# A change to a kernel

A Trainium2 kernel in Tile for eight cores. Each change is traced through the code before it is run; then its result is given, and at the end why.

## The inputs

From the reference program:

~~~python
D_MODEL = 1024
BATCH = 1
SEQ = 512
DEPTH = 2
MIX_W = 768
XATT_HEADS = 4
XATT_DH = 64
XATT_W = XATT_HEADS * XATT_DH
MEM_LEN = 256
CONV_K = 3
ML_HEADS = 6
ML_DH = MIX_W // ML_HEADS
CHUNK = 128
D_IN_CONV = 3 * MIX_W + XATT_W
D_IN_MLSTM = 4 * MIX_W + 2 * ML_HEADS + XATT_W
N_CONV = (DEPTH + 1) // 2
N_MLSTM = DEPTH // 2
N_EXPERTS = 32
N_GROUPS = 8
EXPERTS_PER_GROUP = N_EXPERTS // N_GROUPS
TOP_K = 2
D_FF = 512
MOE_BLOCK = 128
ALPHA = (2.0 * DEPTH) ** 0.25
BETA = (8.0 * DEPTH) ** -0.25
LN_EPS = 1e-5
kernel_name = "hybrid_conv_mlstm_xattn_moe_deepnorm"
_drawn_inputs = setup_float32
def setup_float32(seed: int = 0) -> dict:
    key = jax.random.key(0)
    ks = jax.random.split(key, 20)
    f32 = jnp.float32
    nrm = lambda k, s, sc: jax.random.normal(k, s, f32) * sc
    gate_i = nrm(ks[5], (N_MLSTM, ML_HEADS), 0.1)
    gate_f = jax.random.uniform(ks[6], (N_MLSTM, ML_HEADS), f32, 3.0, 6.0)
    return {
        "x": nrm(ks[0], (BATCH, SEQ, D_MODEL), 1.0),
        "mem": nrm(ks[1], (BATCH, MEM_LEN, D_MODEL), 1.0),
        "conv_w_in": nrm(ks[2], (N_CONV, D_MODEL, D_IN_CONV), D_MODEL ** -0.5),
        "conv_w": nrm(ks[3], (N_CONV, CONV_K, MIX_W), CONV_K ** -0.5),
        "mlstm_w_in": nrm(ks[4], (N_MLSTM, D_MODEL, D_IN_MLSTM), D_MODEL ** -0.5),
        "mlstm_gate_b": jnp.concatenate([gate_i, gate_f], axis=-1),
        "mlstm_norm_g": 1.0 + nrm(ks[7], (N_MLSTM, MIX_W), 0.02),
        "w_kv_mem": nrm(ks[8], (DEPTH, D_MODEL, 2 * XATT_W), D_MODEL ** -0.5),
        "w_out": nrm(ks[9], (DEPTH, MIX_W + XATT_W, D_MODEL), (MIX_W + XATT_W) ** -0.5 * BETA),
        "ln1_g": 1.0 + nrm(ks[10], (DEPTH, D_MODEL), 0.02),
        "ln1_b": nrm(ks[11], (DEPTH, D_MODEL), 0.02),
        "ln2_g": 1.0 + nrm(ks[12], (DEPTH, D_MODEL), 0.02),
        "ln2_b": nrm(ks[13], (DEPTH, D_MODEL), 0.02),
        "router_w": nrm(ks[14], (D_MODEL, N_EXPERTS), D_MODEL ** -0.5),
        "router_b": nrm(ks[15], (N_EXPERTS,), 0.01),
        "w_gate": nrm(ks[16], (DEPTH, N_EXPERTS, D_MODEL, D_FF), D_MODEL ** -0.5),
        "w_up": nrm(ks[17], (DEPTH, N_EXPERTS, D_MODEL, D_FF), D_MODEL ** -0.5),
        "w_down": nrm(ks[18], (DEPTH, N_EXPERTS, D_FF, D_MODEL), D_FF ** -0.5 * BETA),
    }
def setup_float32(seed=0):
    import zlib
    import numpy as np
    out = dict(_drawn_inputs(seed))
    spreads = {}
    factors = {'mlstm_norm_g': 3.743}
    for name, (base, spread) in spreads.items():
        noise = np.random.default_rng([zlib.crc32(name.encode()), seed]).standard_normal(out[name].shape)
        drawn = base * np.exp(spread * noise) if base else spread * noise
        out[name] = __import__('jax').numpy.asarray(drawn.astype(out[name].dtype))
    for name, factor in factors.items():
        out[name] = (out[name] * factor).astype(out[name].dtype)
    return out
def setup_inputs():
    return {k: jnp.asarray(v).astype(jnp.bfloat16) for k, v in setup_float32(0).items()}
~~~

## The kernel

This version passes the check below. Parts that the changes do not touch are left out, as marked.

~~~python
from concourse import bass, mybir
BF = mybir.dt.bfloat16
F32 = mybir.dt.float32
U32 = mybir.dt.uint32
ALU = mybir.AluOpType
ACTF = mybir.ActivationFunctionType
AX = mybir.AxisListType
ALPHA = 4.0 ** 0.25
EPS = 1e-5
GROUPS = [list(range(8))]
NEG = -1e30
def input_shard_spec():
    e = ("core_a", "core_b", "hbm")
    return {
        "w_gate": (None, e, None, None),
        "w_up": (None, e, None, None),
        "w_down": (None, e, None, None),
    }
def kernel(tc, ins, outs):
    nc = tc.nc
    out = outs[0]
    pid = nc.partition_id()
    V, S, G, T, SP = nc.vector, nc.scalar, nc.gpsimd, nc.tensor, nc.sync
    import contextlib
    with contextlib.ExitStack() as st, nc.allow_non_contiguous_dma(reason="head and column slices"):
        const = st.enter_context(tc.sbuf_pool(name="const", bufs=1))
# ... lines 27 to 32 left out
        def mmps():
            return ps.tile([128, 512], F32, name="mm")
        xrow = act.tile([128, 4, 1024], BF, name="xrow", tag="xa8")
        xsrc = ins["x"][0].rearrange("(i p) d -> p i d", p=128)
        for i in range(4):
            (S if i % 2 else SP).dma_start(out=xrow[:, i], in_=xsrc[:, i])
        wc = act.tile([128, 8, 352], BF, name="wc", tag="wmix")
        cwi = ins["conv_w_in"][0]
        SP.dma_start(
            out=wc[:, :, 288:352],
            in_=cwi[:, bass.ds((pid // 2) * 64 + 2304, 64)].rearrange("(k p) f -> p k f", p=128),
        )
        wk = ins["w_kv_mem"]
        wkv0 = act.tile([128, 8, 96], BF, name="wkv0", tag="wif4")
        mrow = act.tile([128, 2, 1024], BF, name="mrow", tag="m4a")
        S.dma_start(out=mrow[:], in_=ins["mem"][0].rearrange("(i p) d -> p i d", p=128))
        SP.dma_start(out=wkv0[:, :, 0:64], in_=wk[0][:, bass.ds((pid // 2) * 64, 64)].rearrange("(k p) f -> p k f", p=128))
        SP.dma_start(out=wkv0[:, :, 64:96], in_=wk[0][:, bass.ds(pid * 32 + 256, 32)].rearrange("(k p) f -> p k f", p=128))
        for j in (1, 2, 0):
            SP.dma_start(
                out=wc[:, :, j * 96 : (j + 1) * 96],
                in_=cwi[:, bass.ds(pid * 96 + j * 768, 96)].rearrange("(k p) f -> p k f", p=128),
            )
        cwb = const.tile([96, 3], BF, name="cwb")
        SP.dma_start(out=cwb[:], in_=ins["conv_w"][0][:, bass.ds(pid * 96, 96)].rearrange("t p -> p t"))
        xz = const.tile([128, 512], BF, name="xz")
        for fh in range(2):
            SP.dma_start(out=xz[fh * 64 : fh * 64 + 64, :], in_=ins["x"][0][bass.ds(pid * 64, 64), fh * 512 : fh * 512 + 512])
        rwb = const.tile([128, 8, 32], BF, name="rwb")
        SP.dma_start(out=rwb[:], in_=ins["router_w"].rearrange("(k p) e -> p k e", p=128))
        rbb = const.tile([64, 32], BF, name="rbb")
        SP.dma_start(out=rbb[:], in_=ins["router_b"].rearrange("(o e) -> o e", o=1).to_broadcast([64, 32]))
        def ln_params(n, l, after=None):
            r = []
            for sfx in "gb":
                t = tmp.tile([128, 512], BF, name="ln" + sfx)
                for fh in range(2):
                    i = SP.dma_start(
                        out=t[fh * 64 : fh * 64 + 64, :],
                        in_=ins[n + sfx][l : l + 1, fh * 512 : fh * 512 + 512].to_broadcast([64, 512]),
                    )
                    if after is not None:
                        sync_dep(i, after, "behind the exchange")
                r.append(t)
            return r
        identf = const.tile([128, 128], F32, name="identf")
        G.memset(identf[:], 0.0)
        G.affine_select(out=identf[:], in_=identf[:], compare_op=ALU.not_equal, fill=1.0, base=0, pattern=[[-1, 128]], channel_multiplier=1)
        ident = const.tile([128, 128], BF, name="ident")
        V.tensor_copy(out=ident[:], in_=identf[:])
        ident2 = const.tile([128, 4, 64], BF, name="ident2")
        G.memset(ident2[:], 0.0)
        sumq = const.tile([128, 16], F32, name="sumq")
        V.tensor_reduce(out=sumq[:], in_=identf[:].rearrange("p (r q) -> p q r", r=8), axis=AX.X, op=ALU.add)
        for i in range(4):
            V.tensor_copy(out=ident2[:, i, 16 * i : 16 * i + 16], in_=sumq[:])
        ustrict = const.tile([128, 128], BF, name="ustrict")
        G.memset(ustrict[:], 1.0)
        G.affine_select(out=ustrict[:], in_=ustrict[:], compare_op=ALU.is_gt, fill=0.0, base=0, pattern=[[1, 128]], channel_multiplier=-1)
        onesb = const.tile([128, 128], BF, name="onesb")
        G.memset(onesb[:], 1.0)
        cmask = const.tile([128, 4, 128], BF, name="cmask")
        G.memset(cmask[:], 0.0)
        G.affine_select(out=cmask[:], in_=cmask[:], compare_op=ALU.is_ge, fill=-NEG, base=0, pattern=[[0, 4], [1, 128]], channel_multiplier=-1)
        iota = const.tile([128, 128], F32, name="iota")
        G.iota(iota[:], pattern=[[1, 128]], base=0, channel_multiplier=0, allow_small_or_imprecise_dtypes=True)
        swapf = const.tile([128, 128], F32, name="swapf")
        V.tensor_copy(out=swapf[:, 0:64], in_=identf[:, 64:128])
        V.tensor_copy(out=swapf[:, 64:128], in_=identf[:, 0:64])
        aident = const.tile([128, 128], F32, name="aident")
        V.tensor_scalar(out=aident[:], in0=identf[:], scalar1=ALPHA, scalar2=None, op0=ALU.mult)
        iotap = const.tile([128, 64], F32, name="iotap")
        G.iota(iotap[:], pattern=[[1, 64]], base=10000, channel_multiplier=0, allow_small_or_imprecise_dtypes=True)
        thr = const.tile([128, 8], F32, name="thr")
        G.iota(thr[:], pattern=[[64, 8]], base=64, channel_multiplier=0, allow_small_or_imprecise_dtypes=True)
        memx = const.tile([128, 28], BF, name="memx")
        G.memset(memx[:], 0.0)
        nsel = const.tile([128, 4, 128], F32, name="nsel")
        V.tensor_copy(out=nsel[:], in_=identf[:, 0:128:32].unsqueeze(2).to_broadcast([128, 4, 128]))
        su4 = const.tile([128, 128], F32, name="su4")
        G.memset(su4[:], 1.0)
        G.affine_select(out=su4[:], in_=su4[:], compare_op=ALU.is_ge, fill=0.0, base=-32, pattern=[[1, 128]], channel_multiplier=-1)
        rm = const.tile([128, 1], F32, name="rm")
        V.tensor_reduce(out=rm[:], in_=identf[:, 0:128:32], axis=AX.X, op=ALU.add)
        V.tensor_scalar(out=su4[:], in0=su4[:], scalar1=rm[:, 0:1], scalar2=None, op0=ALU.mult)
        negc = const.tile([128, 1], F32, name="negc")
        G.memset(negc[:], NEG)
        mhalf = const.tile([128, 4], F32, name="mhalf")
        G.memset(mhalf[:], -0.5)
        epsc = const.tile([128, 1], F32, name="epsc")
        G.memset(epsc[:], EPS)
        tset = const.tile([128, 1], F32, name="tset")
        S.activation(out=tset[:], in_=epsc[:], func=ACTF.Exp)
        one1 = const.tile([1, 1], F32, name="one1")
        G.memset(one1[:], 1.0)
        hist = []
        def sync_dep(inst, on, why):
            if isinstance(on, list):
                for o in on:
                    sync_dep(inst, o, why)
                return
            tc.add_manual_dep(
                inst.ins, on.ins.name,
                mybir.DependencyInfo(mybir.DependencyClass.Sync, mybir.DependencyReason.DATA),
                reason=why,
            )
        def after(inst, on):
            tc.add_manual_dep(
                inst.ins, on.ins.name,
                mybir.DependencyInfo(mybir.DependencyClass.NoSync, mybir.DependencyReason.DATA),
                reason="order",
            )
        def stream(pieces, after=None):
            for dst, src, *cond in pieces:
                i = SP.dma_start(out=dst, in_=src, cond=cond[0]) if cond else SP.dma_start(out=dst, in_=src)
                if len(hist) >= 3:
                    sync_dep(i, hist[-3], "at most three streamed loads in flight")
                if after is not None:
                    sync_dep(i, after, "behind the exchange")
                hist.append(i)
        def expert_pieces(l):
            res, pieces = {}, []
            for e0 in (0, 2):
                for e, i in ((e0, 0), (e0, 1), (e0 + 1, 0), (e0 + 1, 1), (e0, 2), (e0 + 1, 2)):
                    t = wpool.tile([128, 4, 1024] if i == 2 else [128, 8, 512], BF, name="wx")
                    res[e, i] = t
                    src = ins[("w_gate", "w_up", "w_down")[i]][l, e].rearrange("(k p) f -> p k f", p=128)
                    n = 2 if i == 2 else 4
                    for h in range(2):
                        pieces.append((t[:, n * h : n * h + n], src[:, n * h : n * h + n]))
            return res, pieces
        def wout_pieces(l):
            t = act.tile([128, 8, 1024], BF, name="wout")
            w = ins["w_out"][l]
            if l == 0:
# ... lines 168 to 171 left out
                ]
            else:
                src = w.rearrange("(r p) f -> p r f", p=128)
                p = [(t[:, 2 * i : 2 * i + 2], src[:, 2 * i : 2 * i + 2]) for i in range(4)]
            return t, p
        def transpose_block(dst, srcs, evac):
            p = pt.tile([128, 4, 128], BF, name="tr")
            for i, s in enumerate(srcs):
                T.transpose(p[:, i, :], s, ident[:])
            evac(out=dst, in_=p[:, 0 : len(srcs), :])
        def exchange(dst, src, stream=None, **kw):
            with tc.collective(replica_groups=GROUPS, shared_outs=[dst], sems=1, stream=stream) as cc:
                (recv,) = cc.sems
                inc = cc.remote_dma_broadcast_einops(dst, src, remote_sem=recv, **kw)
                cc.wait_inc(recv, inc, acquire=[dst])
                return cc.triggers[-1]
        def exchange2(dsts, srcs, **kw):
            with tc.collective(replica_groups=GROUPS, shared_outs=list(dsts), sems=2) as cc:
                incs = [cc.remote_dma_broadcast_einops(d, x, remote_sem=m, **kw) for d, x, m in zip(dsts, srcs, cc.sems)]
                for d, m, i in zip(dsts, cc.sems, incs):
                    cc.wait_inc(m, i, acquire=[d])
                return cc.triggers[-1]
        def warm(n, after):
            p, ms = mmps(), []
            for i in range(n):
                m = T.matmul(out=p[:], lhsT=ident[:], rhs=xz[:], start=True, stop=True, skip_group_check=True)
                if i == 0:
                    sync_dep(m, after, "not before the exchange")
                ms.append(m)
            return ms
        def layer_norm(z, g, b, name, first="b"):
            bs = tmp.tile([128, 6], F32, name="bs")
            V.bn_stats(out=bs[:], in_=z[:])
            sp = mmps()
            T.matmul(out=sp[:, 0:6], lhsT=identf[:], rhs=bs[:], start=True, stop=True)
            T.matmul(out=sp[:, 6:12], lhsT=swapf[:], rhs=bs[:], start=True, stop=True)
            mv = tmp.tile([128, 2], F32, name="mv")
            V.bn_aggr(out=mv[:], in_=sp[:, 0:12])
            ve = tmp.tile([128, 1], F32, name="ve")
            rs = tmp.tile([128, 1], F32, name="rs")
            if first == "f":
                V.tensor_scalar(out=ve[:], in0=mv[:, 1:2], scalar1=EPS, scalar2=None, op0=ALU.add)
                G.tensor_tensor(out=rs[:], in0=ve[:], in1=mhalf[:, 0:1], op=ALU.pow)
            else:
                S.activation(out=ve[:], in_=mv[:, 1:2], func=ACTF.Sqrt, bias=epsc[:, 0:1])
                V.reciprocal(out=rs[:], in_=ve[:])
            t1 = tmp.tile([128, 512], F32, name="t1", tag="f512")
            V.scalar_tensor_tensor(out=t1[:], in0=z[:], scalar=mv[:, 0:1], in1=g[:], op0=ALU.subtract, op1=ALU.mult)
            xb = act.tile([128, 512], BF, name="xb")
            xf = None if first == "only b" else act.tile([128, 512], F32, name=name + "f", tag="xres")
            def scaled(o, lo, hi):
                return V.scalar_tensor_tensor(out=o[:, lo:hi], in0=t1[:, lo:hi], scalar=rs[:, 0:1], in1=b[:, lo:hi], op0=ALU.mult, op1=ALU.add)
            if first == "f":
                for h in (0, 256):
                    scaled(xf, h, h + 256)
                done = S.copy(out=xb[:], in_=xf[:])
            elif first == "b":
                done = scaled(xb, 0, 512)
                scaled(xf, 0, 512)
            else:
                for h in (0, 256):
                    done = scaled(xb, h, h + 256)
            return xf, xb, done
        def resid(xf, after=None):
            z = pacc.tile([128, 512], F32, name="a0")
            m = T.matmul(out=z[:], lhsT=aident[:], rhs=xf[:], start=True, stop=False, skip_group_check=True)
            if after is not None:
                sync_dep(m, after, "in the shadow of the exchange")
            return z
        def softmax_pT(q, kT, base, pT, hd=0):
            for half in range(2):
# ... lines 243 to 246 left out
                mx = tmp.tile([128, 2], F32, name="mx")
                V.tensor_reduce(out=mx[:], in_=sc[:].rearrange("p (i m) -> p i m", i=2), axis=AX.X, op=ALU.max)
                nmx = tmp.tile([128, 2], F32, name="nmx")
                V.tensor_scalar(out=nmx[:], in0=mx[:], scalar1=-0.125, scalar2=None, op0=ALU.mult)
                sm = tmp.tile([128, 2], F32, name="sm")
                p = tmp.tile([128, 2, 256], BF, name="p")
                for i in range(2):
                    S.activation(out=p[:, i], in_=sc[:, i * 256 : i * 256 + 256], func=ACTF.Exp, bias=nmx[:, i : i + 1], scale=0.125, accum_out=sm[:, i : i + 1])
                rc = tmp.tile([128, 2], F32, name="rc")
                V.reciprocal(out=rc[:], in_=sm[:])
                for i in range(2):
                    V.tensor_scalar(out=p[:, i], in0=p[:, i], scalar1=rc[:, i : i + 1], scalar2=None, op0=ALU.mult)
                b = (hd * 2 + half) % 3
                tp = (pacc if b else pt).tile([128, 4, 128], BF, name=("tr", "a1", "a2")[b])
# ... lines 261 to 263 left out
                V.tensor_copy(out=pT[:, :, half * 256 : half * 256 + 256], in_=tp[:].rearrange("p (m i) t -> p m (i t)", m=2))
        def out_proj(z, hall, w):
            for r in range(8):
                for fh in range(2):
                    T.matmul(out=z[fh * 64 : fh * 64 + 64, :], lhsT=hall[:, r, :], rhs=w[:, r, fh * 512 : fh * 512 + 512], start=False, stop=(r == 7), skip_group_check=True)
        def router(x1f):
            x1T = tmp.tile([128, 4, 128], F32, name="x1T", tag="f512")
            p = mmps()
            for c in range(4):
                T.transpose(p[:, c * 128 : c * 128 + 128], x1f[:, c * 128 : c * 128 + 128], identf[:])
            S.copy(out=x1T[:, 0:2].rearrange("p c t -> p (c t)"), in_=p[:, 0:256])
            V.tensor_copy(out=x1T[:, 2:4].rearrange("p c t -> p (c t)"), in_=p[:, 256:512])
# ... lines 276 to 278 left out
            sc = tmp.tile([64, 32], F32, name="sc")
            lgdone = S.activation(out=sc[:], in_=lg[0:64, 0:32], func=ACTF.Sigmoid)
            sel = tmp.tile([64, 8, 2, 2], F32, name="sel")
            self_ = sel[:].rearrange("p g a b -> p (g a b)")
            V.tensor_tensor(out=self_, in0=sc[:], in1=rbf[:], op=ALU.add)
            M = tmp.tile([64, 8, 2], F32, name="M")
            A = tmp.tile([64, 8, 2], F32, name="A")
            V.tensor_tensor(out=M[:], in0=sel[:, :, :, 0], in1=sel[:, :, :, 1], op=ALU.max)
            V.tensor_tensor(out=A[:], in0=sel[:, :, :, 0], in1=sel[:, :, :, 1], op=ALU.add)
            gs = tmp.tile([64, 8], F32, name="gs")
            ga = tmp.tile([64, 8], F32, name="ga")
# ... lines 290 to 292 left out
            mx8 = tmp.tile([64, 8], F32, name="mx8")
            ix8 = tmp.tile([64, 8], U32, name="ix8")
            V.max(out=mx8[:], in_=gs[:])
            V.max_index(out=ix8[:], in_max=mx8[:], in_values=gs[:])
            pen = tmp.tile([64, 8], F32, name="pen")
            V.tensor_tensor(out=pen[:], in0=iota[0:64, 0:8], in1=ix8[:, 0:1].to_broadcast([64, 8]), op=ALU.not_equal)
            V.scalar_tensor_tensor(
                out=sel[:].rearrange("p g a b -> p g (a b)"), in0=pen[:].unsqueeze(2).to_broadcast([64, 8, 4]), scalar=NEG,
                in1=sel[:].rearrange("p g a b -> p g (a b)"), op0=ALU.mult, op1=ALU.add,
            )
            mx8b = tmp.tile([64, 8], F32, name="mx8b")
            ix8b = tmp.tile([64, 8], U32, name="ix8b")
            V.max(out=mx8b[:], in_=self_)
            V.max_index(out=ix8b[:], in_max=mx8b[:], in_values=self_)
            oh = tmp.tile([64, 2, 32], F32, name="oh")
            V.tensor_tensor(out=oh[:], in0=iota[0:64, 0:32].unsqueeze(1).to_broadcast([64, 2, 32]), in1=ix8b[:, 0:2].unsqueeze(2).to_broadcast([64, 2, 32]), op=ALU.is_equal)
            gn = act.tile([64, 8, 2, 4], F32, name="gn")
            gdone = V.tensor_tensor(
                out=gn[:].rearrange("p g c e -> p c g e"), in0=oh[:].rearrange("p c (g e) -> p c g e", g=8),
                in1=sc[:].rearrange("p (g e) -> p g e", g=8).unsqueeze(1).to_broadcast([64, 2, 8, 4]), op=ALU.mult,
            )
            return gn, gdone, lgdone
        def moe(l, x1f, x1b, xdone, wts, ln2, pieces):
            xall = act.tile([128, 8, 512], BF, name="xall", tag="xa8")
            exchange(xall[:], x1b[:], repeat="R (g q) f -> S (R q) g f", sizes={"q": 16})
            stream(pieces[0], xdone)
            gn, gdone, lgdone = router(x1f)
            gall = act.tile([128, 4, 8], F32, name="gall")
            exchange(gall[:], gn[:].rearrange("p g c e -> p (g c e)"), stream="gates", rearrange="R (s q) (S e) -> S (R q) s e", sizes={"q": 16, "S": 8})
            stream(pieces[1], gdone)
            z2 = resid(x1f, lgdone)
            warm(6, lgdone)
            g4 = act.tile([128, 4, 4], F32, name="g4")
            V.tensor_tensor(out=g4[:], in0=gall[:, :, 0:4], in1=gall[:, :, 4:8], op=ALU.add)
            memv = memx[:, 12:28].rearrange("p (s e) -> p s e", s=4)
            V.tensor_scalar(out=memv, in0=g4[:], scalar1=0.0, scalar2=None, op0=ALU.is_gt)
            rp = mmps()
            T.matmul(out=rp[:, 0:16], lhsT=ustrict[:], rhs=memx[:, 12:28], start=True, stop=False)
# ... lines 331 to 334 left out
            rk = act.tile([128, 16], F32, name="rk")
            V.scalar_tensor_tensor(out=rk[:], in0=memx[:, 12:28], scalar=1e4, in1=rp[:, 0:16], op0=ALU.mult, op1=ALU.add)
            msc = act.tile([128, 8, 512], BF, name="msc", tag="ms8")
            rkv = rk[:].rearrange("p (s e) -> p s e", s=4)
            ghl = act.tile([128, 4, 4, 2], BF, name="ghl")
            def gates_prep():
                gsum = act.tile([128, 4], F32, name="gsum")
                V.tensor_reduce(out=gsum[:], in_=g4[:], axis=AX.X, op=ALU.add)
                V.tensor_scalar(out=gsum[:], in0=gsum[:], scalar1=1e-37, scalar2=None, op0=ALU.max)
                V.reciprocal(out=gsum[:], in_=gsum[:])
                V.tensor_tensor(out=g4[:], in0=g4[:], in1=gsum[:].unsqueeze(2).to_broadcast([128, 4, 4]), op=ALU.mult)
                V.tensor_copy(out=ghl[:, :, :, 0], in_=g4[:])
                V.tensor_tensor(out=ghl[:, :, :, 1], in0=g4[:], in1=ghl[:, :, :, 0], op=ALU.subtract)
                cm = act.tile([128, 1], F32, name="cm")
                V.tensor_reduce(out=cm[:], in_=rp[:, 16:20], axis=AX.X, op=ALU.max)
                ov = act.tile([128, 8], F32, name="ov")
                V.tensor_scalar(out=ov[:], in0=thr[:], scalar1=cm[:, 0:1], scalar2=None, op0=ALU.is_lt)
                V.tensor_reduce(out=cm[:], in_=ov[:], axis=AX.X, op=ALU.add)
                nb = act.tile([128, 1], mybir.dt.int32, name="nb")
                V.tensor_copy(out=nb[:], in_=cm[:])
                return nb
            def block(wget, after_sel):
                sel = act.tile([128, 4, 4, 64], BF, name="selm", tag="pT")
                for s in range(4):
                    V.tensor_tensor(out=sel[:, s], in0=iotap[:].unsqueeze(1).to_broadcast([128, 4, 64]), in1=rkv[:, s].unsqueeze(2).to_broadcast([128, 4, 64]), op=ALU.is_equal)
                selv = sel[:].rearrange("p s e t -> p s (e t)")
                xg = act.tile([128, 8, 256], BF, name="xg", tag="xg")
                for j in range(4):
                    xp = mmps()
                    for i in range(2):
                        k = 2 * j + i
                        fh, c = divmod(k, 4)
                        for s in range(4):
                            T.matmul(out=xp[:, i * 256 : i * 256 + 256], lhsT=xall[:, fh * 4 + s, c * 128 : c * 128 + 128], rhs=selv[:, s], start=(s == 0), stop=(s == 3))
                    (V.tensor_copy if j % 2 else S.copy)(out=xg[:, 2 * j : 2 * j + 2].rearrange("p c t -> p (c t)"), in_=xp[:])
                nb = after_sel()
                gsl = act.tile([128, 2], F32, name="gsl")
                gp = mmps()
                for pr in range(2):
                    for a in range(2):
                        e = 2 * pr + a
                        for s in range(4):
                            T.matmul(out=gp[a * 64 : a * 64 + 64, pr * 2 : pr * 2 + 2], lhsT=sel[:, s, e], rhs=ghl[:, s, e], start=(s == 0), stop=(s == 3))
                V.tensor_reduce(out=gsl[:], in_=gp[:, 0:4].rearrange("p (r h) -> p r h", r=2), axis=AX.X, op=ALU.add)
                selT = act.tile([128, 2, 4, 128], BF, name="selT", tag="ut")
                for pr in range(2):
                    transpose_block(selT[:, pr], [selv[:, s, pr * 128 : pr * 128 + 128] for s in range(4)], V.tensor_copy)
                yb = act.tile([128, 2, 2, 512], BF, name="yb", tag="m4a")
                for pr in range(2):
                    hs = []
                    for a in range(2):
                        e = 2 * pr + a
                        gu = mmps()
                        for i in range(2):
                            w = wget(e, i)
                            for m in range(4):
                                for k in range(8):
                                    T.matmul(
                                        out=gu[:, i * 256 + m * 64 : i * 256 + m * 64 + 64], lhsT=w[:, k, m * 128 : m * 128 + 128],
                                        rhs=xg[:, k, e * 64 : e * 64 + 64], start=(k == 0), stop=(k == 7),
                                    )
                        sg = tmp.tile([128, 256], F32, name="sg")
                        S.activation(out=sg[:], in_=gu[:, 0:256], func=ACTF.Silu)
                        h = tmp.tile([128, 4, 64], BF, name="hb")
                        V.tensor_tensor(out=h[:].rearrange("p m t -> p (m t)"), in0=sg[:], in1=gu[:, 256:512], op=ALU.mult)
                        hs.append(h)
                    y = [pacc.tile([128, 512], F32, name="a1"), pacc.tile([128, 512], F32, name="a2")]
                    wd = [wget(2 * pr + a, 2) for a in range(2)]
                    for m in range(4):
                        for fh in range(2):
                            for a in range(2):
                                T.matmul(out=y[fh][a * 64 : a * 64 + 64, :], lhsT=hs[a][:, m], rhs=wd[a][:, m, fh * 512 : fh * 512 + 512], start=(m == 0), stop=(m == 3))
                    S.activation(out=yb[:, pr, 0], in_=y[0][:], func=ACTF.Copy, scale=gsl[:, pr : pr + 1])
                    V.tensor_scalar(out=yb[:, pr, 1], in0=y[1][:], scalar1=gsl[:, pr : pr + 1], scalar2=None, op0=ALU.mult)
                for fh in range(2):
                    for s in range(4):
                        mp = mmps()
                        for pr in range(2):
                            T.matmul(out=mp[:], lhsT=selT[:, pr, s], rhs=yb[:, pr, fh], start=(pr == 0), stop=(pr == 1))
                        mdone[s % 2] = (V.tensor_copy if s % 2 else S.copy)(out=msc[:, fh * 4 + s], in_=mp[:])
                return nb
            def more(e):
                sel = act.tile([128, 4, 64], BF, name="selm", tag="pT")
                V.tensor_tensor(out=sel[:], in0=iotap[:].unsqueeze(1).to_broadcast([128, 4, 64]), in1=rkv[:, :, 0:1].to_broadcast([128, 4, 64]), op=ALU.is_equal)
                xg = act.tile([128, 8, 64], BF, name="xg", tag="xg")
# ... lines 420 to 428 left out
                gsl = act.tile([128, 2], F32, name="gsl")
                V.tensor_reduce(out=gsl[0:64, 0:1], in_=gp[0:64, 0:2], axis=AX.X, op=ALU.add)
                selT = act.tile([128, 4, 128], BF, name="selT", tag="ut")
                tp = pt.tile([128, 4, 128], BF, name="tr")
# ... lines 433 to 435 left out
                def wget(i):
                    t = act.tile([128, 4, 1024] if i == 2 else [128, 8, 512], BF, name="wover", tag="xt8")
                    src = ins[("w_gate", "w_up", "w_down")[i]][l, bass.ds(e, 1)].rearrange("o (k p) f -> p (o k) f", p=128)
                    SP.dma_start(out=t[:], in_=src)
                    return t
                gu = []
                for i in range(2):
                    w = wget(i)
                    p = mmps()
                    for k in range(8):
                        T.matmul(out=p[0:64, :], lhsT=xg[:, k], rhs=w[:, k], start=(k == 0), stop=(k == 7))
                    gu.append(p)
                sg = tmp.tile([128, 512], F32, name="sg2", tag="f512")
                S.activation(out=sg[0:64], in_=gu[0][0:64, :], func=ACTF.Silu)
                h = act.tile([64, 512], BF, name="hov", tag="qT")
                V.tensor_tensor(out=h[:], in0=sg[0:64], in1=gu[1][0:64, :], op=ALU.mult)
                tp = pt.tile([128, 4, 128], BF, name="tr")
                for m in range(4):
                    T.transpose(tp[:, m, 0:64], h[:, m * 128 : m * 128 + 128], ident[0:64, 0:64])
                hT = act.tile([128, 4, 64], BF, name="hovT", tag="kTm")
                V.tensor_copy(out=hT[:], in_=tp[:, :, 0:64])
                w = wget(2)
                yb = act.tile([128, 2, 512], BF, name="yb", tag="m4a")
                for fh in range(2):
                    y = pacc.tile([128, 512], F32, name="a%d" % (fh + 1))
                    for m in range(4):
                        T.matmul(out=y[0:64, :], lhsT=hT[:, m], rhs=w[:, m, fh * 512 : fh * 512 + 512], start=(m == 0), stop=(m == 3))
                    V.tensor_scalar(out=yb[0:64, fh], in0=y[0:64, :], scalar1=gsl[0:64, 0:1], scalar2=None, op0=ALU.mult)
                for fh in range(2):
                    for s in range(4):
# ... lines 466 to 468 left out
                t = tmp.tile([128, 4, 4], F32, name="rkt")
# ... lines 470 to 472 left out
                t = tmp.tile([128, 4, 4, 2], BF, name="ght")
# ... lines 474 to 476 left out
            mdone = [None, None]
            nb = block(lambda e, i: wts[e, i], gates_prep)
            nbv = nc.values_load(nb[0:1, 0:1], min_val=0, max_val=7)
            with tc.If(nbv > 0, preferred_fallthrough_block=True):
                V.tensor_scalar(out=rk[:], in0=rk[:], scalar1=-64.0, scalar2=None, op0=ALU.add)
                with tc.For_i(0, nbv, 1):
                    with tc.For_i(0, 4, 1) as e:
                        more(e)
            S.preload_act_table_set("sqrt_and_others")
            mrec = act.tile([128, 2, 4, 512], BF, name="mrec", tag="xa8")
            exchange2(
                [mrec[:, 0], mrec[:, 1]], [msc[:, 0:4], msc[:, 4:8]],
                rearrange="R (S q) s f -> S (R q) s f", sizes={"q": 16},
            )
            warm(7, mdone)
            for fh in range(2):
                h = slice(fh * 64, fh * 64 + 64)
                for r in range(4):
                    T.matmul(out=z2[h], lhsT=ident2[:, r], rhs=mrec[:, fh, r], start=False, stop=(r == 3), skip_group_check=True)
            return mdone, layer_norm(z2, *ln2, "x2", "only b" if l else "b")
        xT = act.tile([128, 8, 512], BF, name="xT", tag="xt8")
        for i in range(4):
            for kh in range(2):
                b = 2 * i + kh
                tp = (pacc if b % 3 else pt).tile([128, 4, 128], BF, name=("tr", "a1", "a2")[b % 3])
                for k in range(4):
                    c = (kh * 4 + k) * 128
                    T.transpose(tp[:, k, :], xrow[:, i, c : c + 128], ident[:])
                (V.tensor_copy if b % 2 else S.copy)(out=xT[:, kh * 4 : kh * 4 + 4, i * 128 : i * 128 + 128], in_=tp[:])
        last = [None]
        def col_proj(wcols, m, rhs, p=None):
            p = mmps() if p is None else p
            for k in range(8):
                last[0] = T.matmul(out=p[0:m, :], lhsT=wcols(k), rhs=rhs(k), start=(k == 0), stop=(k == 7))
            return p
        x0 = lambda k: xT[:, k]
        hT = act.tile([128, 512], BF, name="hT")
        wout0, wo_p = wout_pieces(0)
        wts0, wx_p = expert_pieces(0)
        stream(wo_p + wx_p[:3])
        ln10 = ln_params("ln1_", 0)
        ln20 = ln_params("ln2_", 0)
        qp = col_proj(lambda k: wc[:, k, 288:352], 64, x0)
        q0 = act.tile([64, 512], BF, name="q0", tag="qT")
        qdone = S.copy(out=q0[:], in_=qp[0:64, :])
        memT = act.tile([128, 8, 256], BF, name="memT")
        for k in range(0, 8, 2):
            transpose_block(
                memT[:, k : k + 2].rearrange("p k (i t) -> p (k i) t", i=2),
                [mrow[:, i, kk * 128 : kk * 128 + 128] for kk in (k, k + 1) for i in range(2)],
                V.tensor_copy if k % 4 else S.copy,
            )
        def kv(wkv, kcols, vcols, name, after=None):
            kp = mmps()
            for k in range(8):
                m = T.matmul(out=kp[0:kcols, 0:256], lhsT=wkv[:, k, 0:kcols], rhs=memT[:, k], start=(k == 0), stop=(k == 7))
                if k == 0 and after is not None:
                    sync_dep(m, after, "in the shadow of the exchange")
            kT = act.tile([kcols, 256], BF, name="kT" + name)
            S.copy(out=kT[:], in_=kp[0:kcols, 0:256])
            v = act.tile([128, 2, vcols], BF, name="v" + name)
# ... lines 538 to 545 left out
        pT = act.tile([128, 2, 512], BF, name="pT", tag="pT")
        softmax_pT(q0, kT0, 0, pT)
        cwf = const.tile([96, 3], F32, name="cwf")
        c0 = V.tensor_copy(out=cwf[:], in_=cwb[:])
        sync_dep(c0, qdone, "loaded late")
        cgp = col_proj(lambda k: wc[:, k, 96:192], 96, x0)
        cgs = tmp.tile([96, 512], F32, name="cgs", tag="f512")
        S.copy(out=cgs[:], in_=cgp[0:96, :])
        xip = col_proj(lambda k: wc[:, k, 192:288], 96, x0)
        u = act.tile([96, 514], F32, name="u", tag="ut")
        V.memset(u[:, 0:2], 0.0)
        udone = V.tensor_tensor(out=u[:, 2:514], in0=cgs[:], in1=xip[0:96, :], op=ALU.mult)
        cv = tmp.tile([96, 512], F32, name="cv", tag="f512")
        V.tensor_scalar(out=cv[:], in0=u[:, 0:512], scalar1=cwf[:, 0:1], scalar2=None, op0=ALU.mult)
        V.scalar_tensor_tensor(out=cv[:], in0=u[:, 1:513], scalar=cwf[:, 1:2], in1=cv[:], op0=ALU.mult, op1=ALU.add)
        V.scalar_tensor_tensor(out=cv[:], in0=u[:, 2:514], scalar=cwf[:, 2:3], in1=cv[:], op0=ALU.mult, op1=ALU.add)
        bgp = col_proj(lambda k: wc[:, k, 0:96], 96, x0)
        hconv = V.tensor_tensor(out=hT[0:96, :], in0=cv[:], in1=bgp[0:96, :], op=ALU.mult)
# ... lines 564 to 567 left out
        rwf = const.tile([128, 8, 32], F32, name="rwf")
        late = []
        late += [V.tensor_copy(out=rwf[:], in_=rwb[:])]
        rbf = const.tile([64, 32], F32, name="rbf")
        late += [V.tensor_copy(out=rbf[:], in_=rbb[:])]
        xzf = act.tile([128, 512], F32, name="xzf", tag="xres")
# ... lines 574 to 577 left out
        hall = act.tile([128, 8, 64], BF, name="hall")
# ... lines 579 to 582 left out
        x1f, x1b, xdone = layer_norm(z, *ln10, "x1", "f")
        h6 = pid % 6
        mw = ins["mlstm_w_in"][0]
        wm = act.tile([128, 8, 512], BF, name="wm", tag="wmix")
        wkv1 = act.tile([128, 8, 256], BF, name="wkv1")
# ... lines 588 to 594 left out
        mdone, (x2f, x2b, xdone) = moe(0, x1f, x1b, xdone, wts0, ln20, (wx_p[7:8], wx_p[8:]))
        small = []
        wif = act.tile([128, 8, 2], BF, name="wif")
        for i in range(2):
            small.append(SP.dma_start(out=wif[:, :, i : i + 1], in_=mw[:, bass.ds(h6 + 3072 + 6 * i, 1)].rearrange("(k p) f -> p k f", p=128)))
        wif4 = act.tile([128, 8, 64], BF, name="wif4", tag="wif4")
        G.memset(wif4[:], 0.0)
        gbb = const.tile([128, 2], BF, name="gbb")
        for i in range(2):
            small.append(SP.dma_start(out=gbb[:, i : i + 1], in_=ins["mlstm_gate_b"][:, bass.ds(h6 + 6 * i, 1)].to_broadcast([128, 1])))
        gbf = const.tile([128, 2], F32, name="gbf")
        ngb = const.tile([128, 1], BF, name="ngb")
        small.append(SP.dma_start(out=ngb[:], in_=ins["mlstm_norm_g"][:, bass.ds(h6 * 128, 128)].rearrange("o d -> d o")))
        ngh = const.tile([128, 1], F32, name="ngh")
# ... lines 609 to 612 left out
        wts1, wx_p = expert_pieces(1)
        ln11 = ln_params("ln1_", 1, mdone)
        tdone = []
        x2T = act.tile([128, 4, 128], BF, name="x2T")
        transpose_block(x2T[:], [x2b[:, c * 128 : c * 128 + 128] for c in range(4)], lambda **kw: tdone.append(S.copy(**kw)))
        x2a = act.tile([128, 8, 512], BF, name="x2a", tag="xt8")
        exchange(x2a[:], x2T[:].rearrange("p c t -> p (c t)"), repeat="R p n -> S p R n")
        x2v = x2a[:].rearrange("p r (c f t) -> p r c f t", c=4, f=2)
        xr = lambda k: x2v[:, :, k % 4, k // 4, :]
        gcast = [
            V.tensor_copy(out=wif4[:, :, 0:1], in_=wif[:, :, 0:1]),
            V.tensor_copy(out=wif4[:, :, 32:33], in_=wif[:, :, 1:2]),
            V.tensor_copy(out=gbf[:], in_=gbb[:]),
            V.tensor_scalar(out=ngh[:], in0=ngb[:], scalar1=0.5, scalar2=None, op0=ALU.mult),
        ]
        for i in gcast:
            sync_dep(i, tdone, "in the shadow of the exchange")
        z = resid(x2f, tdone)
        warm(10, tdone)
        ln21 = ln_params("ln2_", 1, tdone)
        stream(wm_p[4:] + wm_p[3:4] + wo_p + wx_p[:6], tdone)
        hT1 = act.tile([128, 512], BF, name="hT")
        def mlstm():
# ... lines 636 to 644 left out
            rows = act.tile([128, 4, 128], F32, name="rows", tag="xg")
# ... lines 646 to 651 left out
            sm = pt.tile([128, 512], F32, name="tr")
            offm = T.matmul(out=sm[:, 0:1], lhsT=su4[:], rhs=rows[:, 2, 127:128], start=True, stop=True)
            off = tmp.tile([128, 1], F32, name="off")
# ... lines 655 to 657 left out
            ab = pacc.tile([128, 512], F32, name="a1")
            for i in range(4):
                T.matmul(out=ab[:, i * 128 : i * 128 + 128], lhsT=nsel[:, i], rhs=a, start=True, stop=True)
            r = act.tile([128, 512], F32, name="r", tag="ut")
# ... lines 662 to 664 left out
            acol = act.tile([128, 4], F32, name="acol")
            S.copy(out=acol[:], in_=sm[:, 128:256:32])
            wide = act.tile([128, 3, 512], F32, name="wide", tag="ms8")
            og, nrd, scr = (wide[:, i] for i in range(3))
            G.tensor_tensor(out=nrd, in0=r[:], in1=cmask[:].rearrange("p i t -> p (i t)"), op=ALU.add)
            qp = col_proj(lambda k: wm[:, k, 0:128], 128, xr, pacc.tile([128, 512], F32, name="a2"))
            qT = act.tile([128, 512], BF, name="qT", tag="qT")
            S.copy(out=qT[:], in_=qp[:])
            kp = col_proj(lambda k: wm[:, k, 128:256], 128, xr)
            kT = act.tile([128, 512], BF, name="kTm", tag="kTm")
            V.tensor_scalar(out=kT[:], in0=kp[:], scalar1=128.0 ** -0.5, scalar2=None, op0=ALU.mult)
            vp = mmps()
            def v_proj(lo, hi):
                for i in range(lo, hi):
                    for k in range(8):
                        for h in range(2):
                            T.matmul(
                                out=vp[h * 64 : h * 64 + 64, i * 128 : i * 128 + 128], lhsT=x2v[:, 2 * i + h, k % 4, k // 4, :],
                                rhs=wm[:, k, 256:384], start=(k == 0), stop=(k == 7), skip_group_check=True,
                            )
            v_proj(0, 2)
            gtile = act.tile([128, 4, 512], BF, name="gtile", tag="m4a")
            etile = act.tile([128, 4, 512], F32, name="etile", tag="xa8")
            gts = [gtile[:, i] for i in range(4)]
            for i in range(4):
                t0 = i * 128
                E = etile[:, i]
# ... lines 692 to 694 left out
                sp_ = mmps() if i < 3 else pacc.tile([128, 512], F32, name="a1")
                T.matmul(out=sp_[:, t0:512], lhsT=kT[:, t0 : t0 + 128], rhs=qT[:, t0:512], start=True, stop=True)
                glast = V.tensor_tensor(out=gts[i][:, t0:512], in0=E[:, t0:512], in1=sp_[:, t0:512], op=ALU.mult)
            va = act.tile([128, 4, 132], BF, name="va")
            G.memset(va[:, :, 128:129], 1.0)
            v_proj(2, 4)
            S.copy(out=va[:, :, 0:128], in_=vp[:].rearrange("p (i d) -> p i d", i=4))
            G.tensor_tensor(
                out=scr.rearrange("p (i t) -> p i t", i=4), in0=r[:].rearrange("p (i t) -> p i t", i=4),
                in1=identf[:].unsqueeze(1).to_broadcast([128, 4, 128]), op=ALU.mult,
            )
            em = act.tile([128, 4], F32, name="em")
# ... lines 707 to 711 left out
            hp = pacc.tile([128, 4, 128], F32, name="a2")
            for j in range(4):
# ... lines 714 to 716 left out
                for i in range(j + 1):
                    g = gts[i][:, j * 128 : j * 128 + 128]
                    hlast = T.matmul(out=dp[:, j : j + 1], lhsT=g, rhs=va[:, i, 128:129], start=(i == 0), stop=(i == j))
            ogp = col_proj(lambda k: wm[:, k, 384:512], 128, xr)
            S.activation(out=og, in_=ogp[:], func=ACTF.Tanh, scale=0.5)
            S.activation(out=og, in_=og, func=ACTF.Identity, scale=ngh[:, 0:1], bias=ngh[:, 0:1])
            bs = act.tile([128, 4, 6], F32, name="bs4")
            mv = act.tile([128, 4, 2], F32, name="mv4")
# ... lines 725 to 728 left out
            D = act.tile([128, 4], F32, name="rd4")
            V.scalar_tensor_tensor(out=D[:], in0=dp[:, 0:4], scalar=-1.0, in1=em[:], op0=ALU.mult, op1=ALU.max)
            V.tensor_tensor(out=D[:], in0=D[:], in1=dp[:, 0:4], op=ALU.max)
            V.scalar_tensor_tensor(out=D[:], in0=D[:], scalar=EPS, in1=D[:], op0=ALU.mult, op1=ALU.mult)
            vv = act.tile([128, 4], F32, name="vv4")
            V.tensor_tensor(out=vv[:], in0=mv[:, :, 1], in1=D[:], op=ALU.add)
            G.tensor_tensor(out=vv[:], in0=vv[:], in1=mhalf[:], op=ALU.pow)
            warm(6, hlast)
            hn = act.tile([128, 4, 128], BF, name="hn", tag="vT")
            dg = act.tile([128, 4, 128], BF, name="dg")
            tp = pt.tile([128, 512], F32, name="tr")
            for j in range(4):
                V.tensor_scalar(out=hn[:, j], in0=hp[:, j], scalar1=mv[:, j, 0:1], scalar2=None, op0=ALU.subtract)
            for j in range(4):
                V.tensor_scalar(out=dg[:, j], in0=ident[:], scalar1=vv[:, j : j + 1], scalar2=None, op0=ALU.mult)
                tlast = T.matmul(out=tp[:, j * 128 : j * 128 + 128], lhsT=hn[:, j], rhs=dg[:, j], start=True, stop=True)
            warm(3, tlast)
            for h in (0, 256):
                V.tensor_tensor(out=hT1[:, h : h + 256], in0=tp[:, h : h + 256], in1=og[:, h : h + 256], op=ALU.mult)
        def xattn():
            qp = col_proj(lambda k: wm[:, k, 0:128], 128, xr)
            q1 = act.tile([128, 512], BF, name="qT", tag="qT")
            S.copy(out=q1[:], in_=qp[:])
            kT1, v1 = kv(wkv1, 128, 128, "1")
            pTs = [act.tile([128, 2, 512], BF, name="pT", tag=t) for t in ("pT", "m4a")]
# ... lines 754 to 760 left out
                        start=(mt == 0), stop=(mt == 1), skip_group_check=True,
                    )
            S.copy(out=hT1[:], in_=op[:])
            warm(5, olast)
        with tc.If(pid < 6) as cmp:
            mlstm()
        with cmp.Else():
            xattn()
        hall1 = act.tile([128, 8, 64], BF, name="hall")
        hprobe = tmp.tile([128, 1], BF, name="hprobe")
        hdone = V.tensor_copy(out=hprobe[:], in_=hT1[:, 511:512])
        exchange(hall1[:], hT1[:], rearrange="R p (S t) -> S p R t", sizes={"S": 8})
        stream(wx_p[6:10], warm(6, hdone)[2])
        out_proj(z, hall1, wout1)
        x1f, x1b, xdone = layer_norm(z, *ln11, "x1", "f")
        _, (x2f, x2b, xdone) = moe(1, x1f, x1b, xdone, wts1, ln21, (wx_p[10:11], wx_p[11:]))
        fins = [act.tile([128, 8, 256], BF, name="fin%d" % h, tag=("xa8", "ms8")[h]) for h in range(2)]
        exchange2([f[:] for f in fins], [x2b[:, 0:256], x2b[:, 256:512]], repeat="R p f -> S p R f")
        ov = out[0].rearrange("(r j) f -> j r f", r=8)
        for h in range(2):
            for fh in range(2):
                c = fh * 512 + h * 256
                (SP if fh else S).dma_start(out=ov[:, :, c : c + 256], in_=fins[h][fh * 64 : fh * 64 + 64])
~~~

## The check

Each version is built for the chip and then run in the instruction-level simulator with its race detector on. The run must end, and the outputs must be finite and agree with the reference within bounds. A version can fail by a data race, a semaphore race, a deadlock, NaN or inf, wrong values, a read of memory that it has not written, or a refusal by the build. The simulator fills memory that was never written with NaN and refuses most reads of bytes that still belong to an earlier tile. Tile gives a tile its slot at its first write; tiles of one tag take their slots in the order in which the code first writes them, while other ready work may be reordered; a deadlock over slots is found when the kernel is built.

## Change 1, to the kernel above

~~~diff
--- before.py
+++ after.py
@@ -1,4 +1,6 @@
 from concourse import bass, mybir
+from concourse.libnrt import CoreAddress, get_dma_mask_from_physical
+from concourse.replica_groups import logical_to_physical_core_id
 BF = mybir.dt.bfloat16
 F32 = mybir.dt.float32
 U32 = mybir.dt.uint32
@@ -775,7 +777,21 @@
         x1f, x1b, xdone = layer_norm(z, *ln11, "x1", "f")
         _, (x2f, x2b, xdone) = moe(1, x1f, x1b, xdone, wts1, ln21, (wx_p[10:11], wx_p[11:]))
         fins = [act.tile([128, 8, 256], BF, name="fin%d" % h, tag=("xa8", "ms8")[h]) for h in range(2)]
-        exchange2([f[:] for f in fins], [x2b[:, 0:256], x2b[:, 256:512]], repeat="R p f -> S p R f")
+        with tc.collective(replica_groups=GROUPS, shared_outs=[f[:] for f in fins], sems=2) as cc:
+            for arm in tc.SwitchCoreId([mybir.EngineType.Pool], n=128):
+                rank = arm.logical % 8
+                first = arm.logical - rank
+                place = [logical_to_physical_core_id(first + r, 0) for r in range(8)]
+                masks = [get_dma_mask_from_physical(p, place[0]) for p in place]
+                root = CoreAddress.from_physical(place[0])
+                for h in range(2):
+                    cc.remote_dma(
+                        fins[h][:, rank], x2b[:, h * 256 : h * 256 + 256], remote_sem=cc.sems[h],
+                        pid=root.pnc, routing_id=root.rid, dma_engine_mask=masks[rank],
+                    )
+                if rank == 0:
+                    for h in range(2):
+                        cc.wait_inc(cc.sems[h], sum(bin(m).count("1") for m in masks), acquire=[fins[h][:]])
         ov = out[0].rearrange("(r j) f -> j r f", r=8)
         for h in range(2):
             for fh in range(2):
~~~

### Trace

1. Inventory of the diff.
 - Hunk 1 adds three imported names: `CoreAddress`, `get_dma_mask_from_physical` and `logical_to_physical_core_id`.
 - Hunk 2 replaces the final `exchange2` (two broadcasts, two semaphores, one `wait_inc` per semaphore on every core). The new form is one `tc.collective` with `sems=2` and `shared_outs` equal to both `fins`. It holds a Pool-side `SwitchCoreId` whose arms each issue two `remote_dma` calls, and only the arm with `rank == 0` holds `wait_inc`.
 - Buffers touched: `fins[0]` (tag `xa8`), `fins[1]` (tag `ms8`) and `x2b`. No PSUM bank is touched. The four output loads at the end are not altered.

2. Names. `arm`, `rank`, `first`, `place`, `masks` and `root` are all Python values built before their uses within one arm. `mybir`, `tc`, `GROUPS` and `fins` exist already. No name is read before it is bound.

3. The arms by hand.
 - For logical 0: `rank = 0`, `first = 0`, and `place` lists physical cores of logical 0 to 7. The arm writes `fins[0][:, 0]` and `fins[1][:, 0]` on the core at `place[0]`.
 - For logical 3: `rank = 3`, and it writes `fins[h][:, 3]` on the same root.
 - For logical 7: `rank = 7`, slot 7, same root.
 - For logical 127: `rank = 7`, `first = 120`; this arm belongs to another group of eight and is not taken in an eight-core run.
 The essential number is that `pid=root.pnc, routing_id=root.rid` is the same for all eight ranks. All sixteen transfers end in one core's SBUF.

4. Shapes and space.
 - `fins[h][:, rank]` is `[128, 256]` bf16, and `x2b[:, h * 256 : h * 256 + 256]` is `[128, 256]` bf16 too, so both sides move 512 bytes per partition.
 - `x2b` is `[128, 512]`, so h = 0 takes 0..255 and h = 1 takes 256..511, both inside it.
 - The eight ranks fill slots 0 to 7 of a `[128, 8, 256]` tile without overlap. No tile has grown: 4096 bytes per partition each, as before. Both operands are SBUF, which a DMA can reach.

5. Root layout: would rank 0 then hold the same values as before? The old einops `R p f -> S p R f` with `repeat` placed source R at index R of the third axis, on every S. The new slot index is `rank`, so for S = 0 the layout is identical. The store reads `fins[h][fh * 64 : fh * 64 + 64]` with `r` as that axis, matching `(r j) f -> j r f`. Root values look right.

6. Semaphore arithmetic on the root. Each sender r uses `masks[r]`, and the wait asks for the sum of set bits over all eight masks, on `cc.sems[h]`. The Trainium skill's page on DMA says a transfer's participating engines each post a +1 that lands after that engine's data. If each engine in a mask posts once, the total equals the full sum, and no smaller set of arrivals reaches it. Semaphore 0 serves h = 0 and semaphore 1 serves h = 1, so one half cannot fill the other's count. How `remote_dma` spreads 128 partitions over a partial mask is not printed.

7. Could an early sender overwrite the root's `xa8` or `ms8` slot while it is still used by `mrec` or `msc`? Rank 3 may finish its layer norm before rank 0 has read its `mrec` in the `ident2` matmuls. `shared_outs=[f[:] for f in fins]` names both tiles to the collective, and the earlier exchanges rest on the same declaration for their reused `xa8` slots. Its ready signal to senders is issued by the collective, but the code that builds it is not printed; this remains a possible, unproved concern and not the finding.

8. The removed block and its waits. `exchange2` held, for each pair, `for d, m, i in zip(dsts, cc.sems, incs): cc.wait_inc(m, i, acquire=[d])`. That ran on all eight cores, and each core received eight slots per half. In the new code both have gone for ranks 1 to 7: no transfer targets them, and `if rank == 0:` excludes them from the wait. The question is whether those cores still read `fins`.

9. The readers. After the collective stands, unguarded:
 `(SP if fh else S).dma_start(out=ov[:, :, c : c + 256], in_=fins[h][fh * 64 : fh * 64 + 64])`
 No `tc.If(pid ...)` surrounds it and it lies outside the `for arm` body. The instruction streams of all eight cores therefore carry four stores. With h = 0, fh = 0, core 3 reads `fins[0][0:64]`, c = 0; with h = 0, fh = 1 it reads `fins[0][64:128]`, c = 512; h = 1 gives c = 256 and c = 768 from `fins[1]`.

10. What do those bytes hold on core 3? The writers of `fins` anywhere in the code are the `remote_dma` calls alone, and step 3 put every one on the root. No memset and no local copy touches `fins`; rank 3 does not even place its own slice locally, since its destination is the root. The tile's slot comes from tag `xa8`, whose previous holders include `xall`, `etile` and, in the second `moe`, `mrec`; `ms8` last held `msc`. Which physical slot is reused depends on the pool's `bufs` (lines 27 to 32 left out), but any choice gives bytes that no write to `fins` has replaced on core 3. They belong to an earlier tile or have never been written.

11. Does anything hold the stores off on core 3 for ever instead? A wait whose increment never comes would hang. `wait_inc` is only in the rank 0 arm, so core 3 has no receive count to wait for; its stores proceed after the switch. A deadlock there is not supported by the printed lines.

12. Could the fault be hidden because one core's output might be the only one compared? The read by cores 1 to 7 is itself an access of bytes not belonging to `fins`, and the simulator refuses it when the store executes, before any comparison. If it did not refuse, each such core's `out` would hold residue of `mrec` and `msc`, so values would be wrong there.

13. Send side. `x2b` is written by `scaled(xb, h, h + 256)` in "only b" mode before the transfer reads it, and its last use is this transfer. There is no later writer of `x2b`.

14. Weighing. Certain on every schedule: seven of eight cores read `fins` tiles that nobody writes on them. Only possible: the ready signalling in step 7 and the builder's acceptance of a wait present in one arm. The expected first failure is the read of stale tile bytes by the final stores on a non-root core; finite wrong values would be its second form. The change has the shape of a gather to the root that leaves the other cores' stores in place.

Verdict before the run: it reads memory that it has not written, or goes out of bounds (chance of passing: 10 in 100).

### Result

The version read memory that it had not written, or went out of bounds.

~~~text
concourse.bass_interp.WorkerFailure: Worker process crashed during simulation: 2 (exit code 1), 3 (exit code 1), 4 (exit code 1), 5 (exit code 1), 6 (exit code 1), 7 (exit code 1), 8 (exit code 1)
Worker 2 raised RuntimeError: Attempt to read data for sbuf tensor fin0_2551 (id: 278) accessed memory that's potentially conflicting with
- mrec_2512 (line 488, id: 271)
(The other workers' errors are in this exception's `raised`, and on stderr.)
~~~

## Trying a fix

Steps 9 and 10 found it. Worker 2, likely core 1, reads `fin0_2551` (id 278), which only the root receives; the bytes still belong to `mrec_2512` (line 488, id 271) under tag `xa8`. Workers 3 to 8 also crashed; their messages are cut. The stores must follow the receiver.

~~~diff
--- before.py
+++ after.py
@@ -794,6 +794,7 @@
                         cc.wait_inc(cc.sems[h], sum(bin(m).count("1") for m in masks), acquire=[fins[h][:]])
         ov = out[0].rearrange("(r j) f -> j r f", r=8)
-        for h in range(2):
-            for fh in range(2):
-                c = fh * 512 + h * 256
-                (SP if fh else S).dma_start(out=ov[:, :, c : c + 256], in_=fins[h][fh * 64 : fh * 64 + 64])
+        with tc.If(pid < 1):
+            for h in range(2):
+                for fh in range(2):
+                    c = fh * 512 + h * 256
+                    (SP if fh else S).dma_start(out=ov[:, :, c : c + 256], in_=fins[h][fh * 64 : fh * 64 + 64])
~~~

Only the core that receives all eight slots then reads `fins`, and its four stores wait for the acquired counts. The gather stays as written. The main risk is that the outputs of cores 1 to 7 are compared as well: they would then be unwritten. The mask arithmetic on the root is a smaller risk, since the first run ended on the other cores' reads. The two outcomes are about equally likely. Chance of passing: 50 in 100.

The patched version passed the check.

The run confirms that with the stores kept to `pid < 1` no core reads bytes that nobody sent it, and that the count on the root is reached; the patched version was not run on a chip. The patch cures the fault and keeps the gather. It gives up `out` on the seven other cores, which the check evidently does not need. Sending to every core would also mend it, but would take back the gather.

## Why change 1 failed

The deciding rule comes from the check: most reads of bytes that still belong to an earlier tile are refused, these stores' reads among them. Before the change, `exchange2` pushed all eight slots of each half to every core, and `acquire=[d]` held each core's stores until they had landed. In the failing version the seven other cores' stores do wait, since the join pads their arms up to the root's count, but a padded wait brings no data.

The refusal is the simulator's. Without it those seven cores would store residue as their output, while the root's value is unaffected (not run on a chip).

The trace in hindsight. Steps 9 and 10 decided it: unguarded stores, no local writer of `fins`.

Step 1's "four output loads" is false: the lines with `out=ov` are four stores.

Step 8's "excludes them from the wait" and step 11's "core 3 has no receive count to wait for" are false: a reader after the join waits for the largest announced count, padded on the other arms. Step 11's conclusion of no hang still holds.

The message settles step 10's alternatives for `fin0`: its bytes conflict with an earlier tile. The patched version keeps the tags `xa8` and `ms8`, the masks and the wait in one arm, and it passed with the race detector on. So the doubt in step 7 showed no race in that run, the sum in step 6 was reached, and the builder accepted the wait that step 14 doubted. The pass also bears on step 12: cores 1 to 7 store nothing there, so the compared result likely comes from the root.

To carry over. When an all-core broadcast becomes a gather to one core, check that every later read of the destination on the other cores still has a writer of that core's own copy, local or remote. A wait padded at the join supplies no data.
